# A change to a kernel

A Trainium2 kernel in Tile. Each change is traced through the code before it is run; then its result is given, and at the end why.

## The inputs

From the reference program:

~~~python
D_MODEL = 1024
BATCH = 1
SEQ = 512
DEPTH = 1
CHUNK = 64
HG_HEADS = 8
HG_DK = 64
HG_DV = 64
HG_WIDTH = HG_HEADS * HG_DK
CONV_WIDTH = 512
CONV_K = 3
N_BRANCH = 2
PEER_HEADS = 8
PEER_NKEYS = 128
PEER_N = PEER_NKEYS * PEER_NKEYS
PEER_QDIM = 256
PEER_HALF = PEER_QDIM // 2
PEER_TOPK = 16
PEER_BLOCK = 128
EPS = 1e-6
IN_SPLITS = [HG_WIDTH] * 4 + [CONV_WIDTH] * 3 + [N_BRANCH * D_MODEL]
IN_COLS = sum(IN_SPLITS)
GRID_W = 64
CTX_LEN = 256
N_MIXERS = 2
N_A_LAYERS = (DEPTH + N_MIXERS - 1) // N_MIXERS
N_B_LAYERS = DEPTH // N_MIXERS
POOL_WINDOWS = (2, 4, 8, 16)
POOL_GROUPS = 4
POOL_GROUP_DIM = D_MODEL // POOL_GROUPS
NA_HEADS = 16
NA_HEAD_DIM = D_MODEL // NA_HEADS
WIN_H = 8
WIN_W = 16
COL_BAND = 2 * WIN_W
D_FF = 2816
CONV_W = 3
ADA_CHUNKS = 6
NEG_INF = -1e30
_drawn_inputs = setup_inputs
def setup_inputs(seed=0):
    out = dict(first_inputs(seed))
    for name, value in second_inputs(seed + 1).items():
        if name != "x":
            out[name + "_2"] = value
    return out
def setup_inputs(seed=0):
    import zlib
    import numpy as np
    out = dict(_drawn_inputs(seed))
    spreads = {}
    factors = {'hg_lb_logits': 4.496,
     'hg_out_norm_g': 10.971,
     'norm_final_g': 2.747,
     'mix_pre_g_2': 10.828,
     'mix_post_g_2': 11.461,
     'ffn_pre_g_2': 2.702,
     'ffn_post_g_2': 11.958,
     'ffn_conv_b_2': 7.491,
     'norm_ffn_g': 3.525}
    for name, (base, spread) in spreads.items():
        noise = np.random.default_rng([zlib.crc32(name.encode()), seed]).standard_normal(out[name].shape)
        drawn = base * np.exp(spread * noise) if base else spread * noise
        out[name] = __import__('jax').numpy.asarray(drawn.astype(out[name].dtype))
    for name, factor in factors.items():
        out[name] = (out[name] * factor).astype(out[name].dtype)
    return out
~~~

## The kernel

This version passes the check below. Parts that the changes do not touch are left out, as marked.

~~~python
from contextlib import ExitStack
import concourse.bass as bass
import concourse.tile as tile
from concourse import mybir
from concourse._compat import with_exitstack
F32 = mybir.dt.float32
F32R = mybir.dt.float32r
F16 = mybir.dt.float16
U8 = mybir.dt.uint8
I32 = mybir.dt.int32
U32 = mybir.dt.uint32
AF = mybir.ActivationFunctionType
OP = mybir.AluOpType
AX = mybir.AxisListType
PSUM = bass.MemoryType.PSUM
DRAM = bass.MemoryType.DRAM
P = 128
T = 512
D = 1024
KC = D // P
NT = T // P
EPS = 1e-6
NEG = -3.0e38
NH = 8
NFF = 22
NCAND = 112
GRP = 8
WG = 4
WB = 8
SB = 32
RAW = 2
FINE = 3
TG = 128
ND = T - TG
NEARLY = 72
LAG = 4
LRB = 3
STEP = 4.0
RATE = (0.8, 1.0, 2.8)
DV = (0, 4, 4)
VEC = {}
# ... lines 42 to 50 left out
NVEC = _n
class Weights:
    def __init__(self, nc, pool, sources):
        self.nc, self.pool, self.src = nc, pool, sources
        self.raw, self.parts, self.used = [], [], 0
    def load(self, n):
        while len(self.raw) < min(n, len(self.src)):
            src, k, _ = self.src[len(self.raw)]
            raw = self.pool.tile([P, k, P], F32, name="wraw", tag="wraw", bufs=RAW)
            self.nc.sync.dma_start(raw, src)
            self.raw.append(raw)
    def split(self, n):
        nc = self.nc
        while len(self.parts) < min(n, len(self.src)):
            i = len(self.parts)
            self.load(i + 1)
            raw, (_, k, dv) = self.raw[i], self.src[i]
            hi = self.pool.tile([P, k, P], F32R, name="whi", tag="whi", bufs=FINE)
            nc.scalar.copy(hi, raw)
            lo = self.pool.tile([P, k, P], F32R, name="wlo", tag="wlo", bufs=FINE)
            for e, a, b in ((nc.gpsimd, 0, k - dv), (nc.vector, k - dv, k)):
                if a < b:
                    e.tensor_tensor(lo[:, a:b], raw[:, a:b], hi[:, a:b].bitcast(F32), OP.subtract)
            self.parts.append((hi, lo))
            self.raw[i] = None
            self.load(i + RAW)
    def get(self):
        self.split(self.used + 1)
        w = self.parts[self.used]
        self.parts[self.used] = None
        self.used += 1
        self.split(self.used + FINE - 1)
        return w
@with_exitstack
def block_kernel(ctx, tc, I, out, dbg=None):
    nc = tc.nc
    dbg = dbg or {}
    def dump(name, t):
        if name in dbg:
            nc.sync.dma_start(dbg[name], t)
    cst = ctx.enter_context(tc.tile_pool(name="cst", bufs=1))
    wp = ctx.enter_context(tc.tile_pool(name="wp", bufs=2))
    ps = ctx.enter_context(tc.tile_pool(name="ps", bufs=4, space=PSUM))
    dram = ctx.enter_context(tc.tile_pool(name="dram", bufs=1, space=DRAM))
    ctx.enter_context(tc.manual_schedule())
    HF, HQ, HV, HGATE, CB, CC, CH, GA = 4, 0, 8, 12, 16, 20, 24, 28
    order = [("f", 0), ("q", 0), ("v", 0), ("f", 1), ("q", 1), ("v", 1)]
    order += [(k, c) for c in (0, 1) for k in ("cc", "ch", "cb")]
    order += [("g", 0), ("g", 1)]
    order += [(k, c) for c in (2, 3) for k in ("f", "q", "v")]
    order += [(k, c) for c in (2, 3) for k in ("cc", "ch", "cb")]
    order += [("g", 2), ("g", 3)]
    base = {"f": HF, "q": HQ, "v": HV, "g": HGATE, "cb": CB, "cc": CC, "ch": CH}
    AHEAD = 2
    gates = [(m, b) for m in range(KC) for b in range(2)]
    seq = []
    def use(src, k=KC, dv=0):
        seq.append((src, k, dv))
    for k, c in order:
        use(I["w_in"][base[k] + c])
    for m, b in gates[:2 * AHEAD]:
        use(I["w_in"][GA + 8 * b + m])
    for m in range(KC):
        use(I["w_br"][m])
        for k, b in gates[2 * (m + AHEAD):2 * (m + AHEAD + 1)]:
            use(I["w_in"][GA + 8 * b + k])
    for m in range(KC):
        use(I["w_out"][m])
    for m in range(16):
        use(I["w_q"][m])
    for j in range(NEARLY):
        use(I["u"][j], dv=DV[0])
    for j in range(P + GRP):
        if NEARLY <= j < P:
            use(I["u"][j], dv=DV[2])
        if j >= GRP:
            use(I["v"][j // GRP - 1, j % GRP], dv=DV[2] if NEARLY <= j < P else DV[1])
        if j == P + 4:
            use(I["pool_w"][0])
    use(I["pool_w"][1])
    for f in range(NFF):
        for b in range(2):
            use(I["w_up"][f + NFF * b])
    for m in range(KC):
        for k in range(0, NFF, KC):
            n = min(KC, NFF - k)
            use(I["w_down"][m][:, k:k + n], n)
    W = Weights(nc, wp, seq)
    vec = cst.tile([P, NVEC], F32, name="vec")
    nc.sync.dma_start(vec, I["vecs"])
    xa = cst.tile([P, KC, T], F32, name="xa")
    for c in range(0, KC, 2):
        nc.sync.dma_start(xa[:, c:c + 2], I["xT"][:, c:c + 2])
    W.load(2)
    ident = cst.tile([P, P], F32, name="ident")
    nc.sync.dma_start(ident, I["ident"])
    iof = cst.tile([P, P], F32, name="iof")
    nc.sync.dma_start(iof, I["iota"])
    ones = cst.tile([P, P], F32, name="ones")
    nc.vector.memset(ones, 1.0)
    hones = cst.tile([P, P], F32, name="hones")
    nc.vector.memset(hones, 0.0)
    nc.vector.memset(hones[:64, :64], 1.0)
    nc.vector.memset(hones[64:, 64:], 1.0)
    hh = cst.tile([P, KC, T], F32R, name="hh")
    hl = cst.tile([P, KC, T], F32R, name="hl")
    h = (hh, hl)
    mods = cst.tile([P, 48], F32, name="mods")
    cs = cst.tile([P, 8], F32, name="cs")
    def V(name, i, n=1):
        o, w = VEC[name]
        return vec[:, o + i:o + i + n]
    def acc_tile(name="acc"):
        return ps.tile([P, T], F32, name=name, tag="acc", bufs=3)
    def aux_tile(name="aux", shape=None):
        return ps.tile(shape or [P, T], F32, name=name, tag="aux", bufs=5)
    def split(src, hi, lo, lo_engine=None):
        nc.scalar.copy(hi, src)
        (lo_engine or nc.vector).tensor_tensor(lo, src, hi.bitcast(F32), OP.subtract)
    def mm3(acc, w, wc, x, xc, n, first=True, last=True, t0=0):
        hi, lo = w
        xh, xl = x
        acc = acc[:, :T - t0]
        for k in range(n):
            nc.tensor.matmul(acc, hi[:, wc + k], xh[:, xc + k, t0:], start=first and k == 0, stop=False)
            nc.tensor.matmul(acc, hi[:, wc + k], xl[:, xc + k, t0:], start=False, stop=False)
            nc.tensor.matmul(acc, lo[:, wc + k], xh[:, xc + k, t0:], start=False,
                             stop=last and k == n - 1)
    def product(x, t0=0):
        w = W.get()
        acc = acc_tile()
        mm3(acc, w, 0, x, 0, KC, t0=t0)
        return acc
    def inv_root(ms, rc, r):
        nc.vector.reciprocal(rc, ms)
        nc.scalar.activation(r, rc, AF.Sqrt)
        nc.vector.scalar_tensor_tensor(rc, r, -0.5, r, op0=OP.mult, op1=OP.mult)
        nc.vector.tensor_tensor(rc, rc, ms, OP.mult)
        nc.vector.scalar_tensor_tensor(r, rc, 1.5, r, op0=OP.add, op1=OP.mult)
    def inv_rms_wide(ss, pool, n, ms):
        rc, r = [pool.tile([P, T], F32, name=k, tag="hn" + k, bufs=1) for k in ("rc", "r")]
        nc.vector.tensor_scalar(ms, ss, 1.0 / n, EPS, op0=OP.mult, op1=OP.add)
        inv_root(ms, rc, r)
        return r
    def tokens(ss):
        ms = cst.tile([P, NT], F32, name="ms", tag="ms", bufs=2)
        for t in range(NT):
            junk = cst.tile([P, P], F32, name="diag", tag="diag", bufs=1)
            nc.vector.scalar_tensor_tensor(junk, ss[:, t * P:(t + 1) * P], 1.0, ident, op0=OP.mult,
                                           op1=OP.mult, accum_out=ms[:, t:t + 1])
        nc.vector.tensor_scalar(ms, ms, 1.0 / D, EPS, op0=OP.mult, op1=OP.add)
        return ms
    def spread_tokens(r):
        d = cst.tile([P, NT, P], F32, name="rdiag", tag="rdiag", bufs=1)
        nc.vector.tensor_tensor(d, ident[:, None].to_broadcast([P, NT, P]),
                                r[:, :, None].to_broadcast([P, NT, P]), OP.mult)
        rb = aux_tile("rb")
        nc.tensor.matmul(rb, ones, d.rearrange("p n t -> p (n t)"), start=True, stop=True)
        return rb
    def inv_tokens(ms):
        rc = cst.tile([P, NT], F32, name="rc", tag="rc", bufs=2)
        r = cst.tile([P, NT], F32, name="rt", tag="rt", bufs=2)
        inv_root(ms, rc, r)
        return r
    def inv_rms(ss):
        return spread_tokens(inv_tokens(tokens(ss)))
    def raw_split(c, gain):
        nc.scalar.activation(hh[:, c], xa[:, c], AF.Copy, scale=gain)
        nc.vector.scalar_tensor_tensor(hl[:, c], xa[:, c], gain, hh[:, c].bitcast(F32),
                                       op0=OP.mult, op1=OP.subtract)
    def square(src, pool, scale=1.0, bufs=2):
        sq = pool.tile([P, T], F32, name="sq", tag="sq", bufs=bufs)
        nc.scalar.activation(sq, src, AF.Square, scale=scale)
        return sq
    def add_square(total, src, pool, first, scale=1.0):
        if first:
            nc.scalar.activation(total, src, AF.Square, scale=scale)
        else:
            nc.vector.tensor_tensor(total, total, square(src, pool, scale), OP.add)
    def over_features(sq, first=True, last=True, ss=None):
        ss = ss or aux_tile("ss")
        nc.tensor.matmul(ss, ones, sq, start=first, stop=last)
        return ss
    later = []
    def flush():
        todo = later[:]
        later.clear()
        for f in todo:
            f()
    with ExitStack() as st:
        pa = st.enter_context(tc.tile_pool(name="pa", bufs=1))
        yah = pa.tile([P, 4, T], F32R, name="yah")
        yal = pa.tile([P, 4, T], F32R, name="yal")
        ybh = pa.tile([P, 4, T], F32R, name="ybh")
        ybl = pa.tile([P, 4, T], F32R, name="ybl")
        r0 = pa.tile([P, T], F32, name="r0")
        lb = pa.tile([P, 4], F32, name="lb")
        lbm = pa.tile([P, 4], F32, name="lbm")
        le = pa.tile([P, 2, 4], F32, name="le")
        l0, l1 = V("lb0", 0, 4), V("lb1", 0, 4)
        nc.vector.tensor_tensor(lbm, l0, l1, OP.max)
        nc.vector.tensor_tensor(le[:, 0], l0, lbm, OP.subtract)
        nc.vector.tensor_tensor(le[:, 1], l1, lbm, OP.subtract)
        nc.scalar.activation(le, le, AF.Exp)
        nc.vector.tensor_tensor(lbm, le[:, 0], le[:, 1], OP.add)
        nc.vector.reciprocal(lbm, lbm)
        nc.vector.tensor_tensor(lb, le[:, 0], lbm, OP.mult)
        nc.vector.tensor_scalar(lbm, lb, -1.0, 1.0, op0=OP.mult, op1=OP.add)
        nc.scalar.activation(cs, V("c", 0, 8), AF.Sigmoid)
        nc.vector.tensor_tensor(cs, cs, V("c", 0, 8), OP.mult)
        masks = pa.tile([P, 8, P], U8, name="masks")
        with tc.tile_pool(name="pn", bufs=1) as pn:
            for c in range(KC):
                raw_split(c, V("norm_mix_g", c))
                if c == 1:
                    W.split(1)
            sq0 = pn.tile([P, T], F32, name="sq0")
            for c in range(KC):
                add_square(sq0, xa[:, c], pn, c == 0)
            mf = pn.tile([P, 8, P], F32, name="mf")
            nc.sync.dma_start(mf, I["masks"])
            nc.gpsimd.tensor_copy(masks, mf)
            acc0 = product(h)
            nc.scalar.copy(r0, inv_rms(over_features(sq0)))
        def ada():
            blocks = [(n, c) for n in range(12) for c in range(KC)]
            raws, ready = [], []
            def load():
                if len(raws) < len(blocks):
                    n, c = blocks[len(raws)]
                    raws.append(pa.tile([P, T], F32, name="araw", tag="araw", bufs=3))
                    nc.sync.dma_start(raws[-1], I["ada_w"][n][:, c])
            def columns(n, a):
                pt = aux_tile("pt", [P, 4, P])
                for k in range(4):
                    nc.tensor.transpose(pt[:, k], a[:, k * P:(k + 1) * P], ident)
                nc.vector.tensor_reduce(mods[:, 4 * n:4 * n + 4], pt, AX.X, OP.add)
            load()
            load()
            for i, (n, c) in enumerate(blocks):
                raw = raws[i]
                raws[i] = None
                if c == 0:
                    a = pa.tile([P, T], F32, name="aacc", tag="aacc", bufs=2)
                    nc.vector.tensor_scalar(a, raw, cs[:, c:c + 1], None, op0=OP.mult)
                else:
                    nc.vector.scalar_tensor_tensor(a, raw, cs[:, c:c + 1], a, op0=OP.mult, op1=OP.add)
                load()
                if c == 3 and ready:
                    later.append(ready.pop())
                if c == KC - 1:
                    ready.append(lambda n=n, a=a: columns(n, a))
                yield
            later.append(ready.pop())
        adas = ada()
        def adapt(n=2):
            for _ in range(n):
                next(adas, None)
        gt = {}
        def gate():
            m, b = gates.pop(0)
            acc = product(h)
            g = pa.tile([P, T], F32, name="gt", tag=f"gt{b}", bufs=AHEAD + 1)
            nc.vector.tensor_tensor(g, acc, r0, OP.mult)
            nc.scalar.activation(g, g, AF.Sigmoid)
            gt[m, b] = g
        with tc.tile_pool(name="ph", bufs=1) as ph:
            kps, prs = [], []
            for i in range(2):
                kp = ph.tile([P, 2, T], F32, name=f"kp{i}")
                nc.gpsimd.memset(kp[64:, 0], 0.0)
                nc.gpsimd.memset(kp[:64, 1], 0.0)
                pr = ph.tile([P, 2, 10, P], F32, name=f"pr{i}")
                nc.gpsimd.memset(pr[:, :, 0:4], 0.0)
                kps.append(kp)
                prs.append(pr)
            fs, qs, vs, gs, conv = {}, {}, {}, {}, {}
            def halves():
                return ((s, slice(64 * s, 64 * s + 64)) for s in range(2))
            def finish(kind, c, acc):
                def normed(name, bufs=2):
                    t = ph.tile([P, T], F32, name=name, tag=name, bufs=bufs)
                    nc.vector.tensor_tensor(t, acc, r0, OP.mult)
                    return t
                if kind == "f":
                    f = normed("f")
                    nc.scalar.activation(f, f, AF.Sigmoid)
                    nc.vector.tensor_scalar(f, f, lbm[:, c:c + 1], lb[:, c:c + 1],
                                            op0=OP.mult, op1=OP.add)
                    for s, q in halves():
                        nc.vector.tensor_scalar(kps[c % 2][q, s], f[q], -1.0, 1.0,
                                                op0=OP.mult, op1=OP.add)
                    fs[c] = f
                elif kind == "q":
                    qc = normed("qc")
                    sg = ph.tile([P, T], F32, name="sgq", tag="sg", bufs=1)
                    nc.scalar.activation(sg, qc, AF.Sigmoid)
                    nc.vector.scalar_tensor_tensor(qc, qc, 0.125, sg, op0=OP.mult, op1=OP.mult)
                    qs[c] = qc
                elif kind == "v":
                    vt = normed("vt", 1)
                    def turn():
                        pv = aux_tile("pv", [P, NT, P])
                        for t in range(NT):
                            nc.tensor.transpose(pv[:, t], vt[:, t * P:(t + 1) * P], ident)
                        v = ph.tile([P, NT, P], F32, name="v", tag="v", bufs=2)
                        nc.scalar.copy(v, pv)
                        vs[c] = v
                    later.append(turn)
                elif kind == "g":
                    g = normed("sgg")
                    sg = ph.tile([P, T], F32, name="sgg1", tag="sg", bufs=1)
                    nc.scalar.activation(sg, g, AF.Sigmoid)
                    nc.vector.tensor_tensor(g, g, sg, OP.mult)
                    gs[c] = g
                elif kind == "cc":
                    cc = normed("cc", 1)
                    nc.gpsimd.tensor_tensor(cc, cc, r0, OP.mult)
                    conv["cc"] = cc
                elif kind == "ch":
                    z = ph.tile([P, T + 2], F32, name="z", tag="z", bufs=1)
                    nc.gpsimd.memset(z[:, 0:2], 0.0)
                    nc.vector.tensor_tensor(z[:, 2:], acc, conv["cc"], OP.mult)
                    y = conv["cc"]
                    nc.vector.tensor_scalar(y, z[:, 0:T], V("conv_w", c), None, op0=OP.mult)
                    for i in (1, 2):
                        nc.vector.scalar_tensor_tensor(y, z[:, i:T + i], V("conv_w", 4 * i + c), y,
                                                       op0=OP.mult, op1=OP.add)
                    nc.gpsimd.tensor_tensor(y, y, r0, OP.mult)
                    conv["y"] = y
                elif kind == "cb":
                    y = conv["y"]
                    nc.vector.tensor_tensor(y, y, acc, OP.mult)
                    split(y, ybh[:, c], ybl[:, c], nc.gpsimd)
                    dump(f"yb{c}", y)
            idx = {(t, t): t for t in range(4)}
            idx.update({(1, 0): 4, (3, 2): 5, (2, 0): 6, (3, 0): 7, (2, 1): 8, (3, 1): 9})
            def hgrn(c):
                qc, tot, kp, pr = qs[c], fs[c], kps[c % 2], prs[c % 2]
                def scores(mi):
                    for s in range(2):
                        sc = aux_tile("sc", [P, NT, P])
                        for t in range(NT):
                            b = slice(t * P, (t + 1) * P)
                            nc.tensor.matmul(sc[:, t], kp[:, s, b], qc[:, b], start=True, stop=True)
                        nc.vector.copy_predicated(
                            pr[:, s, 0:4], masks[:, mi:mi + 1].to_broadcast([P, NT, P]), sc)
                def blocks(pairs, o):
                    for s in range(2):
                        sc = aux_tile("sc", [P, NT, P])
                        for i, (tb, sb) in enumerate(pairs):
                            nc.tensor.matmul(sc[:, i], kp[:, s, sb * P:(sb + 1) * P],
                                             qc[:, tb * P:(tb + 1) * P], start=True, stop=True)
                        nc.scalar.copy(pr[:, s, o:o + len(pairs)], sc[:, :len(pairs)])
                scores(7)
                nc.vector.tensor_tensor(qc, qc, tot, OP.mult)
                yield
                for li in range(9):
                    m = 1 << li
                    if li < 7:
                        scores(li)
                    elif li == 7:
                        blocks([(1, 0), (3, 2)], 4)
                    else:
                        blocks([(2, 0), (3, 0), (2, 1), (3, 1)], 6)
                        yield
                        break
                    nb = T // (2 * m)
                    tv = tot.rearrange("p (b two) -> p b two", two=2)
                    qv = qc.rearrange("p (b two m) -> p b two m", two=2, m=m)
                    nc.vector.tensor_tensor(qv[:, :, 1], qv[:, :, 1],
                                            tv[:, :, 0:1].to_broadcast([P, nb, m]), OP.mult)
                    for s, q in halves():
                        kv = kp[q, s].rearrange("p (b two m) -> p b two m", two=2, m=m)
                        nc.gpsimd.tensor_tensor(kv[:, :, 0], kv[:, :, 0],
                                                tv[q, :, 1:2].to_broadcast([64, nb, m]), OP.mult)
                    tot = ph.tile([P, nb], F32, name="tot", tag=f"tot{li}", bufs=2)
                    nc.vector.tensor_tensor(tot, tv[:, :, 0], tv[:, :, 1], OP.mult)
                    yield
                po = aux_tile("po")
                for s, q in halves():
                    for t in range(NT):
                        for sb in range(t + 1):
                            nc.tensor.matmul(po[q, t * P:(t + 1) * P], vs[c][:, sb, q],
                                             pr[:, s, idx[t, sb]], start=sb == 0, stop=sb == t)
                osq = ph.tile([P, T], F32, name="osq", tag="osq", bufs=1)
                nc.scalar.activation(osq, po, AF.Square)
                yield
                pss = aux_tile("pss")
                nc.tensor.matmul(pss, hones, osq, start=True, stop=True)
                r = inv_rms_wide(pss, ph, 64, osq)
                yield
                nc.vector.scalar_tensor_tensor(r, po, V("hg_out_norm_g", c), r, op0=OP.mult, op1=OP.mult)
                nc.vector.tensor_tensor(r, r, gs[c], OP.mult)
                dump(f"ya{c}", r)
                split(r, yah[:, c], yal[:, c], nc.gpsimd)
            gens, queue, ready = [], list(range(4)), set()
            def advance():
                for g in gens[:]:
                    if next(g, "end") == "end":
                        gens.remove(g)
                if queue and queue[0] in ready and len(gens) < 2:
                    gens.append(hgrn(queue.pop(0)))
            for i, (kind, c) in enumerate(order):
                acc = product(h) if i else acc0
                flush()
                finish(kind, c, acc)
                advance()
                if i > 3:
                    adapt()
                if kind == "v":
                    ready.add(c)
            flush()
            while gens or queue:
                if len(gates) > 2 * (KC - AHEAD):
                    gate()
                    adapt()
                advance()
        with tc.tile_pool(name="pm", bufs=1) as pm:
            mh = pm.tile([P, KC, T], F32R, name="mh")
            ml = pm.tile([P, KC, T], F32R, name="ml")
            while len(gates) > 2 * (KC - AHEAD):
                gate()
                adapt()
            def merge(m, pa_, pb_):
                a, b = gt[m, 0], gt[m, 1]
                nc.vector.tensor_tensor(a, pa_, a, OP.mult)
                nc.vector.tensor_tensor(b, pb_, b, OP.mult)
                nc.gpsimd.tensor_tensor(a, a, b, OP.add)
                def halve():
                    split(a, mh[:, m], ml[:, m])
                if m < KC - 1:
                    later.append(halve)
                else:
                    halve()
            for m in range(KC):
# ... lines 487 to 490 left out
                mm3(pb_, w, 4, (ybh, ybl), 0, 4)
                flush()
                merge(m, pa_, pb_)
                adapt()
# ... lines 495 to 500 left out
            sq1 = pm.tile([P, T], F32, name="sq1")
# ... lines 502 to 512 left out
            r1 = cst.tile([P, T], F32, name="r1", tag="r1", bufs=1)
# ... lines 514 to 517 left out
    def col(name):
        return cst.tile([P, KC], F32, name=name)
    def mod(i):
        return mods[:, 8 * i:8 * i + 8]
    gs1, gp1, gs2, gp2 = col("gs1"), col("gp1"), col("gs2"), col("gp2")
    for t, i, n in ((gs1, 1, "mix_pre_g"), (gs2, 4, "ffn_pre_g")):
        nc.gpsimd.tensor_scalar(t, mod(i), 1.0, None, op0=OP.add)
        nc.gpsimd.tensor_tensor(t, t, V(n, 0, 8), OP.mult)
    for t, i, n in ((gp1, 2, "mix_post_g"), (gp2, 5, "ffn_post_g")):
        nc.gpsimd.tensor_tensor(t, mod(i), V(n, 0, 8), OP.mult)
    nc.gpsimd.tensor_tensor(gs1, gs1, V("norm_final_g", 0, 8), OP.mult)
    nc.gpsimd.tensor_tensor(gp1, gp1, V("pool_scale", 0, 8), OP.mult)
    wdr = dram.tile([ND // SB, P, P, SB], F32, name="wdr")
    gdr = dram.tile([NEARLY, P, ND], F32, name="gdr")
# ... lines 532 to 534 left out
    def top16(jobs):
        for v, ix, s in jobs:
            nc.vector.max(v[:, 0:8], s)
        for v, ix, s in jobs:
            nc.vector.max_index(ix[:, 0:8], v[:, 0:8], s)
        for v, ix, s in jobs:
            nc.vector.match_replace(s, v[:, 0:8], s, NEG)
        for v, ix, s in jobs:
            nc.vector.max(v[:, 8:16], s)
        for v, ix, s in jobs:
            nc.vector.max_index(ix[:, 8:16], v[:, 8:16], s)
    with ExitStack() as mixing:
        pb = mixing.enter_context(tc.tile_pool(name="pb", bufs=1))
        ht = pb.tile([P, KC, P], F32, name="ht")
        act = pb.tile([P, P], F32, name="act")
        gg = pb.tile([P, P], F32, name="gg")
        iu = pb.tile([P, P], I32, name="iu")
        ot = pb.tile([P, D], F32, name="ot")
        nc.gpsimd.memset(ot, 0.0)
        pe = mixing.enter_context(tc.tile_pool(name="pe", bufs=1))
        st2 = ExitStack()
        pt_ = st2.enter_context(tc.tile_pool(name="pt", bufs=1))
        tops = [pt_.tile([P, 16, 16], F32, name=f"tv{t}") for t in range(NT)]
        topi = [pt_.tile([P, 16, 16], U32, name=f"ti{t}") for t in range(NT)]
        iot = pt_.tile([P, P, WB], F16, name="iot")
        iot16 = pt_.tile([P, 16, 16], F16, name="iot16")
        with tc.tile_pool(name="pq", bufs=1) as pq:
            keys = pq.tile([P, 16, P], F32, name="keys")
            nc.sync.dma_start(keys, I["keys"])
            hs = []
            for c in range(KC):
                hs.append(pq.tile([P, T], F32, name=f"h{c}"))
            def rows_of_h():
                for b in range(2):
                    pht = aux_tile("pht", [P, 4, P])
                    for k in range(4):
                        nc.tensor.transpose(pht[:, k], hs[4 * b + k][:, :P], ident)
                    nc.scalar.copy(ht[:, 4 * b:4 * b + 4], pht)
                nc.vector.tensor_copy(iot, iof[:, :, None].to_broadcast([P, P, WB]))
                nc.vector.tensor_copy(iot16, iof[:, :16, None].to_broadcast([P, 16, 16]))
            for m in range(16):
                acc = q0[m] if m < 2 else product(h)
                flush()
                q = pq.tile([P, T], F32, name="q", tag="q", bufs=2)
                if m < KC:
                    nc.vector.tensor_tensor(q, acc, r1, OP.mult)
                    nc.vector.scalar_tensor_tensor(hs[m], xa[:, m], V("norm_ffn_g", m), r1,
                                                   op0=OP.mult, op1=OP.mult)
                else:
                    nc.scalar.copy(q, acc)
                if m == KC - 1:
                    for c in range(KC):
                        split(hs[c], hh[:, c], hl[:, c], nc.gpsimd if c % 2 else nc.vector)
                    later.append(rows_of_h)
                def score(m=m, q=q):
                    psc = aux_tile("psc", [P, NT, P])
                    for t in range(NT):
                        nc.tensor.matmul(psc[:, t], q[:, t * P:(t + 1) * P], keys[:, m],
                                         start=True, stop=True)
                    s = pq.tile([P, NT, P], F32, name="s", tag="s", bufs=3)
                    nc.scalar.copy(s, psc)
                    top16([(tops[t][:, m], topi[t][:, m], s[:, t]) for t in range(NT)])
                later.append(score)
            flush()
        rows, fetched = [], [0]
        def fetch():
# ... lines 601 to 616 left out
            if n < 2 * P:
                b, k = divmod(n, P)
                x = pe.tile([P, D], F32, name="rows", tag="rows", bufs=LAG)[:TG]
# ... lines 620 to 624 left out
        def fetches(rate):
            credit[0] += rate if chosen else 0
            while credit[0] >= 1 and fetched[0] < 2 * P + LAG:
                credit[0] -= 1
                fetch()
        def product1():
            acc = product(h, TG)
            g = pe.tile([P, ND], F32, name="ga", tag="ga", bufs=4)
            nc.scalar.activation(g, acc[:, :ND], AF.Gelu)
            return g
        def route(pool):
            def sb(name, shape, dt=F32, bufs=1):
                return pool.tile(shape, dt, name=name, tag=name, bufs=bufs)
# ... lines 638 to 706 left out
                def turn(four=four, ft=ft):
                    pt = aux_tile("pt", [P, 4, P])
                    for i in range(4):
                        nc.tensor.transpose(pt[:, i], four[:, i], ident)
                    nc.scalar.copy(ft, pt)
                    fts[t] = ft
# ... lines 713 to 715 left out
            def grid(t):
# ... lines 717 to 732 left out
                for u in range(max(0, TG - t * P), P, WB):
                    if u % SB == 0:
                        stage = sb("stage", [P, P, SB], F32, 2)
                    def row(i):
                        return ft[:, i, None, u:u + WB].to_broadcast([P, P, WB])
                    L = sb("L", [P, P, WB], F16, LRB)
                    R = sb("R", [P, P, WB], F16, LRB)
# ... lines 740 to 749 left out
        def spill(j):
            g = product1()
            nc.scalar.dma_start(gdr[j], g)
        with tc.tile_pool(name="pr", bufs=1) as pr_:
            pick, lay, fts = route(pr_)
            turns, spare = [pick, lay], 0.0
            for j in range(NEARLY - GRP):
# ... lines 757 to 768 left out
                ROUTED = j if not turns else 0
# ... lines 770 to 776 left out
        W_ = T + 16
        pu = mixing.enter_context(tc.tile_pool(name="pu", bufs=1))
        us = []
        for c in range(KC):
            u = pu.tile([P, W_], F32, name=f"u{c}")
# ... lines 782 to 784 left out
        sq2 = pu.tile([P, T], F32, name="sq2")
        sq3 = pu.tile([P, T], F32, name="sq3")
        shh = pu.tile([P, KC, 2], F32R, name="shh")
        shl = pu.tile([P, KC, 2], F32R, name="shl")
        zc = pu.tile([P, KC], F32, name="zc")
        st3 = ExitStack()
        pd = st3.enter_context(tc.tile_pool(name="pd", bufs=1))
        NG = P // GRP
        wts, hid, loaded = {}, {}, {}
        def load_early(j):
            if j < NEARLY:
                loaded[j] = pe.tile([P, ND], F32, name="gr", tag="ga", bufs=4)
                nc.sync.dma_start(loaded[j], gdr[j])
        def load_gates(g):
            if g < P // WG:
                wts[g] = pd.tile([P, ND // SB, WG, SB], F32, name="wt", tag="wt", bufs=2)
                nc.sync.dma_start(wts[g], wdr[:, :, WG * g:WG * g + WG].rearrange("b i j t -> i b j t"))
        def hidden(j, a):
            av = a.rearrange("p (b t) -> p b t", t=SB)
            nc.vector.tensor_tensor(av, av, wts[j // WG][:, :, j % WG], OP.mult)
            xh = pd.tile([P, ND], F32R, name="xh", tag="xh", bufs=2 * GRP)
            xl = pd.tile([P, ND], F32R, name="xl", tag="xl", bufs=2 * GRP)
            split(a, xh, xl)
            hid[j] = xh, xl
        def product2(g, m):
            vh, vl = W.get()
            po = aux_tile("po2")[:, :ND]
            for i in range(GRP):
                xh, xl = hid[GRP * g + i]
                nc.tensor.matmul(po, vh[:, i], xh, start=i == 0, stop=False)
                nc.tensor.matmul(po, vh[:, i], xl, start=False, stop=False)
                nc.tensor.matmul(po, vl[:, i], xh, start=False, stop=i == GRP - 1)
            return po
        z = {}
        def mixed(g, w, o):
            for m in range(2):
                c = 2 * g + m
                z[c] = acc_tile() if g < 2 else aux_tile()
                mm3(z[c], w, o + 2 * m, h, 2 * g, 2)
                if g < 2:
                    nc.scalar.copy(us[c][:, 8:8 + T], z[c])
        def shifted(g, w, o):
            for m in range(2):
                c = 2 * g + m
                for k in range(2):
                    for n, (a, b) in enumerate(((w[0], shh), (w[0], shl), (w[1], shh))):
                        nc.tensor.matmul(zp[:, 2 * c:2 * c + 2], a[:, o + 2 * m + k], b[:, 2 * g + k],
                                         start=k == 0 and n == 0, stop=k == 1 and n == 2)
        def done(m):
            if m < KC - 1:
                raw_split(m, gs1[:, m:m + 1])
            add_square(sq2, xa[:, m], pu, m == 0)
            add_square(sq3, xa[:, m], pu, m == 0, V("norm_final_g", m))
            if m == KC - 1:
                raw_split(m, gs1[:, m:m + 1])
        load_gates(0)
        load_early(0)
        load_early(1)
        for j in range(P + GRP):
            g, q = divmod(j, GRP)
            a = None
            if j < GRP:
                spill(NEARLY - GRP + j)
            if j < P:
                load_early(j + 2)
                if j % WG == 1:
                    load_gates(j // WG + 1)
                a = loaded.pop(j) if j < NEARLY else product1()
                if j >= GRP:
                    fetches(RATE[1 + (j >= NEARLY)])
            if g:
                po = product2(g - 1, q)
                flush()
            if a is not None:
                hidden(j, a)
            if g:
                nc.vector.tensor_tensor(xa[:, q, TG:], po, xa[:, q, TG:], OP.add)
                if g == NG:
                    done(q)
                    if q == 0:
                        split(mod(0)[:, :, None].to_broadcast([P, KC, 2]), shh, shl)
                    elif q == 4:
                        zp = aux_tile("zp")
# ... lines 868 to 871 left out
            if j == P - 1:
                while fetched[0] < 2 * P + LAG:
                    fetch()
                for b in range(2):
                    pot = aux_tile("pot", [P, 4, P])
                    for c in range(4):
                        nc.tensor.transpose(pot[:, c, :TG], ot[:TG, (4 * b + c) * P:(4 * b + c + 1) * P],
                                            ident[:TG, :TG])
                    nc.vector.tensor_tensor(xa[:, 4 * b:4 * b + 4, :TG], pot[:, :, :TG],
                                            xa[:, 4 * b:4 * b + 4, :TG], OP.add)
        flush()
        st3.close()
        dump("x2", xa)
        p2 = mixing.enter_context(tc.tile_pool(name="p2", bufs=1))
        rf = p2.tile([P, T], F32, name="rf")
        r3 = p2.tile([P, T], F32, name="r3")
        with tc.tile_pool(name="pp", bufs=1) as pp:
            edge = pp.tile([P, 4, 2, 8], F32, name="edge")
            nc.sync.dma_start(edge, I["edge"])
            yp = pp.tile([P, KC, T], F32, name="yp")
            w = W.get()
            shifted(2, w, 0)
            shifted(3, w, 4)
            nc.scalar.copy(zc, zp.rearrange("p (c two) -> p c two", two=2)[:, :KC, 0])
            ss2, ss3 = over_features(sq2), over_features(sq3)
            mixed(3, w, 4)
            ms, ms3 = tokens(ss2), tokens(ss3)
            m3 = p2.tile([P, NT], F32, name="m3")
# ... lines 900 to 905 left out
            def normed_u(g):
                for c in (2 * g, 2 * g + 1):
                    uu = us[c][:, 8:8 + T]
                    nc.vector.tensor_tensor(uu, uu if c < 4 else z[c], r3, OP.mult)
                    nc.scalar.activation(uu, uu, AF.Identity, bias=zc[:, c:c + 1])
            sums = {}
            def window(g, e):
                w = 2 << g
                for c in (2 * g, 2 * g + 1):
                    s, n, h_ = us[c], W_, 1
                    while h_ < w:
                        n -= h_
                        s2 = pp.tile([P, W_], F32, name="s2", tag=f"s{h_}{c % 2}", bufs=2)
# ... lines 919 to 923 left out
                    sums[c] = s
            def centred(g, first=False, last=False):
                w = 2 << g
                o = 8 - w // 2
                for k in range(2):
                    c = 2 * g + k
                    uu = us[c][:, 8:8 + T]
                    nc.vector.scalar_tensor_tensor(uu, sums[c][:, o:o + T], 1.0 / w, uu,
                                                   op0=OP.mult, op1=OP.subtract)
                    over_features(square(uu, pp, V("pool_scale", c), 4), first and k == 0, last and k == 1, ssy)
                    nc.scalar.activation(yp[:, c], uu, AF.Copy, scale=gp1[:, c:c + 1])
            def x_final(c):
                nc.vector.scalar_tensor_tensor(xa[:, c], xa[:, c], V("norm_final_g", c), rf,
                                               op0=OP.mult, op1=OP.mult)
# ... lines 938 to 951 left out
            ry = p2.tile([P, T], F32, name="ry")
# ... lines 953 to 972 left out
    with ExitStack() as st:
        pz = st.enter_context(tc.tile_pool(name="pz", bufs=1))
        ah = pz.tile([P, NFF, T], F32R, name="ah")
        al = pz.tile([P, NFF, T], F32R, name="al")
        with tc.tile_pool(name="pf", bufs=1) as pf:
            us2 = {}
            def scaled(c):
                us2[c] = pf.tile([P, T], F32, name="u2", tag="u2", bufs=3)
                nc.vector.scalar_tensor_tensor(us2[c], xa[:, c], gs2[:, c:c + 1], r,
                                               op0=OP.mult, op1=OP.mult)
                nc.scalar.activation(hh[:, c], us2[c], AF.Identity, bias=mod(3)[:, c:c + 1])
# ... lines 984 to 989 left out
            for f in range(NFF):
                hv = []
                for b in range(2):
                    i = f + NFF * b
                    acc = product(h)
                    hb = pf.tile([P, T], F32, name="hf", tag=f"hf{b}", bufs=2)
# ... lines 996 to 1007 left out
        with tc.tile_pool(name="pg", bufs=1) as pg:
            fo = pg.tile([P, KC, T], F32, name="fo")
            sqf = pg.tile([P, T], F32, name="sqf")
# ... lines 1011 to 1020 left out
            rg = pg.tile([P, T], F32, name="rg")
# ... lines 1022 to 1027 left out
def _layout(x):
    import numpy as np
    f = lambda n: np.asarray(x[n])
    def cols(a):
        return a.reshape(-1, P).T
    def tiles(w):
        k, m = w.shape
        return w.reshape(k // P, P, m // P, P).transpose(2, 1, 0, 3)
# ... lines 1036 to 1044 left out
    a = {
# ... lines 1046 to 1053 left out
        "w_in": tiles(f("w_in")[0]),
# ... lines 1055 to 1067 left out
        "iota": np.tile(np.arange(P, dtype=np.float32), (P, 1)),
        "masks": np.stack(masks, axis=1).astype(np.float32),
        "edge": np.tile(np.stack([np.stack([e[:8], e[-8:]]) for e in edge])[None], (P, 1, 1, 1)),
    }
    return {n: np.ascontiguousarray(v) for n, v in a.items()}
def kernel(**inputs):
# ... lines 1074 to 1078 left out
    I = {n: nc.dram_tensor("in_" + n, a.shape, mybir.dt.from_np(a.dtype), kind="ExternalInput").ap()
         for n, a in arrays.items()}
    out = nc.dram_tensor("out", (P, KC, T), F32, kind="ExternalOutput").ap()
# ... lines 1082 to 1087 left out
~~~

## The check

Each version is built for the chip and then run in the instruction-level simulator with its race detector on. The run must end, and the outputs must be finite and agree with the reference within bounds. A version can fail by a data race, a semaphore race, a deadlock, NaN or inf, wrong values, a read of memory that it has not written, or a refusal by the build. The simulator fills memory that was never written with NaN and refuses most reads of bytes that still belong to an earlier tile. Tile gives a tile its slot at its first write; tiles of one tag take their slots in the order in which the code first writes them, while other ready work may be reordered; a deadlock over slots is found when the kernel is built. The race detector takes semaphore waits and drains, with what follows from them, as order. Queue order serves between TensorE's matmuls and transposes, except in the row-tile case below; on another engine it does not order a compute instruction's write after an earlier compute instruction's read, whatever the distance. It also counts as data races, when nothing orders them, two engines on one PSUM bank and 32-partition quadrant, reads included; two matmuls from different row tiles of one tiling mode into one bank and quadrant; and two Pool instructions in which different Q7 cores both read or both write the same 16 partitions, the cores being counted from each operand's start partition. A wait on an engine's compute instruction covers its earlier compute instructions. Most reads of SBUF or PSUM bytes last written under another tensor's name are refused, padding included.

## Change 1, to the kernel above

~~~diff
--- before.py
+++ after.py
@@ -101,13 +101,13 @@
     order += [(k, c) for c in (2, 3) for k in ("cc", "ch", "cb")]
     order += [("g", 2), ("g", 3)]
     base = {"f": HF, "q": HQ, "v": HV, "g": HGATE, "cb": CB, "cc": CC, "ch": CH}
-    AHEAD = 2
+    AHEAD = 3
     gates = [(m, b) for m in range(KC) for b in range(2)]
     seq = []
     def use(src, k=KC, dv=0):
         seq.append((src, k, dv))
     for k, c in order:
-        use(I["w_in"][base[k] + c])
+        use(I["w_in"][base[k] + c], dv=0 if seq else KC)
     for m, b in gates[:2 * AHEAD]:
         use(I["w_in"][GA + 8 * b + m])
     for m in range(KC):
@@ -141,17 +141,20 @@
     xa = cst.tile([P, KC, T], F32, name="xa")
     for c in range(0, KC, 2):
         nc.sync.dma_start(xa[:, c:c + 2], I["xT"][:, c:c + 2])
+        if c == 0:
+            W.load(1)
     W.load(2)
     ident = cst.tile([P, P], F32, name="ident")
     nc.sync.dma_start(ident, I["ident"])
-    iof = cst.tile([P, P], F32, name="iof")
-    nc.sync.dma_start(iof, I["iota"])
     ones = cst.tile([P, P], F32, name="ones")
     nc.vector.memset(ones, 1.0)
+    warm = cst.tile([P, 2], F32, name="warm")
+    nc.scalar.activation(warm, ones[:, :2], AF.Copy)
     hones = cst.tile([P, P], F32, name="hones")
     nc.vector.memset(hones, 0.0)
     nc.vector.memset(hones[:64, :64], 1.0)
     nc.vector.memset(hones[64:, 64:], 1.0)
+    eye64 = cst.tile([P, 64], F32, name="eye64")
     hh = cst.tile([P, KC, T], F32R, name="hh")
     hl = cst.tile([P, KC, T], F32R, name="hl")
     h = (hh, hl)
@@ -187,29 +190,27 @@
         nc.vector.scalar_tensor_tensor(rc, r, -0.5, r, op0=OP.mult, op1=OP.mult)
         nc.vector.tensor_tensor(rc, rc, ms, OP.mult)
         nc.vector.scalar_tensor_tensor(r, rc, 1.5, r, op0=OP.add, op1=OP.mult)
-    def inv_rms_wide(ss, pool, n, ms):
-        rc, r = [pool.tile([P, T], F32, name=k, tag="hn" + k, bufs=1) for k in ("rc", "r")]
-        nc.vector.tensor_scalar(ms, ss, 1.0 / n, EPS, op0=OP.mult, op1=OP.add)
-        inv_root(ms, rc, r)
-        return r
-    def tokens(ss):
-        ms = cst.tile([P, NT], F32, name="ms", tag="ms", bufs=2)
-        for t in range(NT):
-            junk = cst.tile([P, P], F32, name="diag", tag="diag", bufs=1)
-            nc.vector.scalar_tensor_tensor(junk, ss[:, t * P:(t + 1) * P], 1.0, ident, op0=OP.mult,
+    def tokens(ss, n=D, w=P):
+        eye = ident if w == P else eye64
+        ms = cst.tile([P, T // w], F32, name="ms", tag=f"ms{w}", bufs=2)
+        for t in range(T // w):
+            junk = cst.tile([P, w], F32, name="diag", tag="diag", bufs=1)
+            nc.vector.scalar_tensor_tensor(junk, ss[:, t * w:(t + 1) * w], 1.0, eye, op0=OP.mult,
                                            op1=OP.mult, accum_out=ms[:, t:t + 1])
-        nc.vector.tensor_scalar(ms, ms, 1.0 / D, EPS, op0=OP.mult, op1=OP.add)
+        nc.vector.tensor_scalar(ms, ms, 1.0 / n, EPS, op0=OP.mult, op1=OP.add)
         return ms
-    def spread_tokens(r):
-        d = cst.tile([P, NT, P], F32, name="rdiag", tag="rdiag", bufs=1)
-        nc.vector.tensor_tensor(d, ident[:, None].to_broadcast([P, NT, P]),
-                                r[:, :, None].to_broadcast([P, NT, P]), OP.mult)
+    def spread_tokens(r, w=P):
+        n, eye = T // w, ident if w == P else eye64
+        d = cst.tile([P, n, w], F32, name="rdiag", tag="rdiag", bufs=1)
+        nc.vector.tensor_tensor(d, eye[:, None].to_broadcast([P, n, w]),
+                                r[:, :, None].to_broadcast([P, n, w]), OP.mult)
         rb = aux_tile("rb")
-        nc.tensor.matmul(rb, ones, d.rearrange("p n t -> p (n t)"), start=True, stop=True)
+        nc.tensor.matmul(rb, ones if w == P else hones, d.rearrange("p n t -> p (n t)"),
+                         start=True, stop=True)
         return rb
     def inv_tokens(ms):
-        rc = cst.tile([P, NT], F32, name="rc", tag="rc", bufs=2)
-        r = cst.tile([P, NT], F32, name="rt", tag="rt", bufs=2)
+        rc, r = [cst.tile(list(ms.shape), F32, name=k, tag=f"{k}{ms.shape[1]}", bufs=2)
+                 for k in ("rc", "rt")]
         inv_root(ms, rc, r)
         return r
     def inv_rms(ss):
@@ -247,31 +248,34 @@
         lb = pa.tile([P, 4], F32, name="lb")
         lbm = pa.tile([P, 4], F32, name="lbm")
         le = pa.tile([P, 2, 4], F32, name="le")
-        l0, l1 = V("lb0", 0, 4), V("lb1", 0, 4)
-        nc.vector.tensor_tensor(lbm, l0, l1, OP.max)
-        nc.vector.tensor_tensor(le[:, 0], l0, lbm, OP.subtract)
-        nc.vector.tensor_tensor(le[:, 1], l1, lbm, OP.subtract)
-        nc.scalar.activation(le, le, AF.Exp)
-        nc.vector.tensor_tensor(lbm, le[:, 0], le[:, 1], OP.add)
-        nc.vector.reciprocal(lbm, lbm)
-        nc.vector.tensor_tensor(lb, le[:, 0], lbm, OP.mult)
-        nc.vector.tensor_scalar(lbm, lb, -1.0, 1.0, op0=OP.mult, op1=OP.add)
-        nc.scalar.activation(cs, V("c", 0, 8), AF.Sigmoid)
-        nc.vector.tensor_tensor(cs, cs, V("c", 0, 8), OP.mult)
         masks = pa.tile([P, 8, P], U8, name="masks")
         with tc.tile_pool(name="pn", bufs=1) as pn:
             for c in range(KC):
                 raw_split(c, V("norm_mix_g", c))
-                if c == 1:
-                    W.split(1)
+                if c in (0, KC - 1):
+                    W.split(1 + c % 2)
             sq0 = pn.tile([P, T], F32, name="sq0")
             for c in range(KC):
                 add_square(sq0, xa[:, c], pn, c == 0)
             mf = pn.tile([P, 8, P], F32, name="mf")
             nc.sync.dma_start(mf, I["masks"])
             nc.gpsimd.tensor_copy(masks, mf)
-            acc0 = product(h)
-            nc.scalar.copy(r0, inv_rms(over_features(sq0)))
+            first = [product(h), product(h)]
+            rt0 = inv_tokens(tokens(over_features(sq0)))
+            l0, l1 = V("lb0", 0, 4), V("lb1", 0, 4)
+            nc.vector.tensor_tensor(lbm, l0, l1, OP.max)
+            nc.vector.tensor_tensor(le[:, 0], l0, lbm, OP.subtract)
+            nc.vector.tensor_tensor(le[:, 1], l1, lbm, OP.subtract)
+            nc.scalar.activation(le, le, AF.Exp)
+            nc.vector.tensor_tensor(lbm, le[:, 0], le[:, 1], OP.add)
+            nc.vector.reciprocal(lbm, lbm)
+            nc.vector.tensor_tensor(lb, le[:, 0], lbm, OP.mult)
+            nc.vector.tensor_scalar(lbm, lb, -1.0, 1.0, op0=OP.mult, op1=OP.add)
+            nc.scalar.activation(cs, V("c", 0, 8), AF.Sigmoid)
+            nc.vector.tensor_tensor(cs, cs, V("c", 0, 8), OP.mult)
+            nc.gpsimd.tensor_tensor(eye64, ident[:, :64], ident[:, 64:], OP.add)
+            first.append(product(h))
+            nc.scalar.copy(r0, spread_tokens(rt0))
         def ada():
             blocks = [(n, c) for n in range(12) for c in range(KC)]
             raws, ready = [], []
@@ -310,6 +314,7 @@
         def gate():
             m, b = gates.pop(0)
             acc = product(h)
+            flush()
             g = pa.tile([P, T], F32, name="gt", tag=f"gt{b}", bufs=AHEAD + 1)
             nc.vector.tensor_tensor(g, acc, r0, OP.mult)
             nc.scalar.activation(g, g, AF.Sigmoid)
@@ -438,10 +443,14 @@
                 yield
                 pss = aux_tile("pss")
                 nc.tensor.matmul(pss, hones, osq, start=True, stop=True)
-                r = inv_rms_wide(pss, ph, 64, osq)
+                ms = tokens(pss, 64, 64)
                 yield
-                nc.vector.scalar_tensor_tensor(r, po, V("hg_out_norm_g", c), r, op0=OP.mult, op1=OP.mult)
-                nc.vector.tensor_tensor(r, r, gs[c], OP.mult)
+                rb = spread_tokens(inv_tokens(ms), 64)
+                nc.vector.scalar_tensor_tensor(gs[c], po, V("hg_out_norm_g", c), gs[c],
+                                               op0=OP.mult, op1=OP.mult)
+                yield
+                r = gs[c]
+                nc.vector.tensor_tensor(r, r, rb, OP.mult)
                 dump(f"ya{c}", r)
                 split(r, yah[:, c], yal[:, c], nc.gpsimd)
             gens, queue, ready = [], list(range(4)), set()
@@ -452,7 +461,7 @@
                 if queue and queue[0] in ready and len(gens) < 2:
                     gens.append(hgrn(queue.pop(0)))
             for i, (kind, c) in enumerate(order):
-                acc = product(h) if i else acc0
+                acc = first[i] if i < 3 else product(h)
                 flush()
                 finish(kind, c, acc)
                 advance()
@@ -559,6 +568,8 @@
         iot = pt_.tile([P, P, WB], F16, name="iot")
         iot16 = pt_.tile([P, 16, 16], F16, name="iot16")
         with tc.tile_pool(name="pq", bufs=1) as pq:
+            iof = pq.tile([P, P], F32, name="iof")
+            nc.sync.dma_start(iof, I["iota"])
             keys = pq.tile([P, 16, P], F32, name="keys")
             nc.sync.dma_start(keys, I["keys"])
             hs = []
@@ -847,9 +858,12 @@
                 spill(NEARLY - GRP + j)
             if j < P:
                 load_early(j + 2)
-                if j % WG == 1:
+                if j % WG == 0:
                     load_gates(j // WG + 1)
-                a = loaded.pop(j) if j < NEARLY else product1()
+                if j < NEARLY:
+                    hidden(j, loaded.pop(j))
+                else:
+                    a = product1()
                 if j >= GRP:
                     fetches(RATE[1 + (j >= NEARLY)])
             if g:
~~~

### Trace

**Step 1, the hunks in order.**
- `AHEAD` goes from 2 to 3: six early gates, `gt0`/`gt1` at 4 slots each. The first weight gets `dv=KC`.
- `W.load(1)` moves between the `xa` loads; `iof` leaves `cst`; `warm` [P,2] and `eye64` [P,64] join it.
- `inv_rms_wide` goes. `tokens` and `spread_tokens` take a width; tags become `ms128`/`ms64`, `rc4`/`rc8`, `rt4`/`rt8`; `diag` and `rdiag` are shared by both widths.
- The prologue splits weight 1 early, issues three products ahead, and moves the `lb`/`cs` block and the `r0` spread later.
- `gate` gains `flush()`.
- `hgrn` normalises through `tokens(pss, 64, 64)` and `spread_tokens(..., 64)`, with `gs[c]` updated in place and one more `yield`.
- The order loop takes `first[i]` for i < 3.
- `iof` is allocated and loaded in `pq`.
- `load_gates` moves to `j % WG == 0`; early `hidden` runs before `product2`.

**Step 2, the weight stream.** Does consumption still match `seq`? The argument `0 if seq else KC` is evaluated before the append, so only tile 0 gets KC. Then GpSimd's range is 0..0, skipped by `if a < b`, and VectorE writes 0..8, so `lo` is complete. Six gate tiles follow `order`, and `len(gates) > 2 * (KC - AHEAD)` is 16 > 10, which consumes six. After `w_br[m]`, tiles 2(m+3) and 2(m+3)+1 follow: 6, 7 at m=0, 14, 15 at m=4, none from m=5. Where merging calls `gate` is partly in left-out lines; the printed sequence is consistent with that loop.

**Step 3, weight slots.** `W.split(1)` at c=0 and `W.split(2)` at c=7 write parts 0 and 1. The first `get` asks for `split(3)`, filling three `whi` slots. The second asks for `split(4)`; part 3 takes part 0's slot, whose matmuls were emitted by the first product. The third asks for part 4 over part 1, already consumed. `wraw` tile i+2 reuses raw i only after its split. Every wait points backwards in the code.

**Step 4, three held accumulators.** Do `first`'s tiles block? The `acc` tag has exactly 3 banks, and `over_features` and `spread_tokens` use `aux`. The fourth product, at i=3, comes after `finish` has read `first[0]`. No cycle forms.

**Step 5, moved scalars.** `lb`, `lbm` and `cs` are written before `ada` is stepped and before any `finish`. `r0` is copied after `spread_tokens(rt0)` and before `finish("f", 0, ...)`. The first `tokens` uses `ident`, so it does not need `eye64`. `warm` reads `ones[:, :2]` after its memset, and nothing reads `warm`.

**Step 6, width-64 arithmetic.** `eye64 = ident[:, :64] + ident[:, 64:]` is 1 where j = p mod 64, written whole on GpSimd from SBUF, which is legal. `pss` holds per-half sums. `ms[p, t]` therefore takes `pss[p, 64t + p mod 64]`, for t = 0..7; token 0 comes at t=0, p=0, token 292 at t=4, p=36, token 511 at t=7, p=63. The mean divides by 64. In `spread_tokens`, `d` is [P,8,64], and `hones` sums only a half's partitions, so column 64n+j of either half receives that half's `r[j, n]`. Both halves come back in place, and `inv_root` is the same formula.

**Step 7, operands.** The Trainium skill's PSUM page permits at most one PSUM tensor input to a VectorE instruction. `po` with `gs[c]`, `r` with `rb`, and `ss` slices with `eye` each have one. Outputs are fp32 in SBUF. `rb` is 512 fp32, one bank. In-place outputs share exactly their input's pattern.

**Step 8, generator timing.** Is `gs[c]` ready? `hgrn(0)` joins at i=3 and takes step 1 at i=4; the `gs` read is step 13, at i=16, and `g0` was finished at i=12. For c=1 it is i=19 against 13. Heads 2 and 3 join at i=17 and 20, reaching step 13 at trips 30 and 33, after `gs[2]` and `gs[3]` at i=26 and 27. The extra step ends head 0 at i=17; `v2` becomes ready only after i=16, so head 2 still enters at i=17. `sgg` has two slots: `gs[2]` reuses `gs[0]`, last read by `split` at i=17. `pr0` is rewritten at i=18, after head 0's `po` at i=14.

**Step 9, aux banks.** Now `rb` survives a yield. At that point head A no longer needs `po`. Two live long tiles plus a transient `sc`, `pv` or `pt` fit five banks. Even in strict rotation, from `rb` to its read come at most two `sc` and one `pv`: three allocations, below five. Distinct tiles hold distinct banks, so no bank is shared across engines without a Tile wait.

**Step 10, the flush in `gate`.** Could `halve` lose its source? `later` is copied and cleared, then run, and no entry calls `gate`. For gate m+3 the live `gt` tiles are m..m+3, four, matching `AHEAD + 1`; the flush also precedes the new tile's first write. `columns` adds only a transient aux tile.

**Step 11, space.** `pa` grows by 4096 bytes and `ph` loses `hnrc` and `hnr`, 4096. `cst` loses 512 and gains 256 for `eye64`, 32 for `warm` and 192 for three two-slot tags, 480 in all. `pq` gains 512. Growth in the `pm` phase is about 4 KiB; its left-out tiles prevent a total, but the printed `ph` tiles are about 58 KiB against 32 KiB for `mh` and `ml` plus 2 KiB for `sq1`.

**Step 12, `iof`.** Both printed reads are in `rows_of_h`, queued at m=7 and flushed at m=8, inside `pq`, after the DMA written under that name. Whether `route` reads it is left out; `iot` and `iot16` outlive `pq`, as its grids need.

**Step 13, expert loop.** Could `wts[2]` overwrite a live tile? At j=4 it replaces `wts[0]`, last read in `hidden(3)`, one trip earlier. At j=76, `wts[20]` replaces `wts[18]`, last read at j=75. At j=124 the index 32 is refused by `g < P // WG`. `hidden(8g)` reuses the slots of group g-2, last read by `product2` at 8g-1. The `ga` tag at j=0 holds gr0, gr1, the spill and gr2, four slots; j=1's spill takes gr0 after `hidden(0)`. For early j, `a` stays `None`, so `hidden` is not repeated.

**Step 14, forecast.** No printed path reaches a fault. The riskiest new access is the late read of `rb` with the in-place `gs[c]`; five aux banks and `gs` being finished four trips earlier close it. Residual risk lies in `iof` uses and `pm` space within left-out lines. The forecast is that the version passes.

Verdict before the run: it passes the check (chance of passing: 88 in 100).

### Result

The version passed the check.

## Why change 1 passed

A near version deadlocked:

~~~text
DeadlockException: Deadlock detected!
Tile araw_2437 (needed by I-2438, InstDMACopy from kernel.py::280) is waiting for a slot of tag 'araw' (without tag= or offset=, a tile's tag is its name) of pool 'pa' (bufs=3); all of that tag's slots are held by araw_2367, araw_2370, araw_2434.
Tile aacc_2432 (needed by I-2433, InstTensorScalarPtr from kernel.py::293) is waiting for a slot of tag 'aacc' (without tag= or offset=, a tile's tag is its name) of pool 'pa' (bufs=2); all of that tag's slots are held by aacc_1884, aacc_2148.
If the tiles on a line above must be live at the same time, raise bufs= for their tag or give some of them another tag.
[cut]
~~~

From that version to this one (the hunks that bear on the fault; 8 others are left out):

~~~diff
--- before.py
+++ after.py
@@ -309,4 +315,5 @@
             m, b = gates.pop(0)
             acc = product(h)
+            flush()
             g = pa.tile([P, T], F32, name="gt", tag=f"gt{b}", bufs=AHEAD + 1)
             nc.vector.tensor_tensor(g, acc, r0, OP.mult)
~~~

The easiest place to break was the two-slot `aacc` tag during the early gates. After the 28 trips of `order`, `adapt` has run 24 times, so 48 blocks (n = 0 to 5) are done. The accumulator of n=5 still waits for `columns(5)`, which reaches `later` at block 51 (n=6, c=3), during the second gate's `adapt`.

With `AHEAD = 3` six gates follow in the `while gens or queue` loop, and their `adapt` calls cover blocks 48 to 59. Block 56 (n=7, c=0) needs a third `aacc` slot during the fifth gate's `adapt`. The near version has no flush there, so the reader that would free n=5's slot is not yet in the code.

The message fits this: I-2433 waits for `aacc_2432`, with the slots held by `aacc_1884` and `aacc_2148`. The `araw` line likely follows: blocks 56, 57 and 58 hold its three slots while 59 waits.

In this version `flush()` in `gate` emits `columns(5)` in the third gate, before block 56. The starting kernel needed no such line: `AHEAD = 2` gave four gates, blocks 48 to 55, and the merge loop's `flush()` came next.

A rule that fits the message is to emit the accesses that free a slot before the write that needs it, since a reader left for later may itself wait behind that write. A deadlock found in the build gives no program, so none reaches a chip.

The trace in hindsight. The forecast was right. Step 10 came to the deciding line but checked only `halve`'s source, the `gt` slots and the aux tile; it never counted the `aacc` slots that the flush releases, so the real risk was left open. The last step named `rb` and `gs[c]` as riskiest; that closes on recount (`gs[0]` first read in `hgrn` at i=16, `g0` finished at i=12), but it is not where the near version failed. The pass settles, for the simulator, the doubts about `iof` in `route` and space in `pm`, both resting on left-out lines in steps 11 and 12. Step 2 rested partly on unseen merge lines.

To carry over. When a change lengthens a stretch of code that advances a generator, count how many new tiles of each tag it first writes before the next flush emits the deferred readers that release the old ones.
